# A change to a kernel

A Trainium2 kernel in raw Bass. Each change is traced through the code before it is run; then its result is given, and at the end why.

## The inputs

From the reference program:

~~~python
D_MODEL = 1024
BATCH = 1
SEQ = 256
DEPTH = 1
HEAD_DIM = 64
N_HEADS_MOBA = 8
N_HEADS_FOX = 8
MOBA_WIDTH = N_HEADS_MOBA * HEAD_DIM
FOX_WIDTH = N_HEADS_FOX * HEAD_DIM
MIX_WIDTH = MOBA_WIDTH + FOX_WIDTH
IN_WIDTH = 3 * MOBA_WIDTH + 3 * FOX_WIDTH + N_HEADS_FOX
MOBA_BLOCK = 256
MOBA_TOPK = 3
MOBA_QCHUNK = 64
FOX_QBLOCK = 128
N_BUCKETS = 32
MAX_DISTANCE = 128
N_MEM = 256
XATTN_HEADS = 4
XATTN_HEAD_DIM = D_MODEL // XATTN_HEADS
PEER_HEADS = 8
PEER_NKEYS = 128
PEER_N_EXPERTS = PEER_NKEYS * PEER_NKEYS
PEER_TOPK = 16
PEER_DKEY = 128
PEER_TOKEN_CHUNK = 128
EPS = 1e-6
NEG_INF = -1e30
kernel_name = "hymba_moba_fox_peer_layer"
_drawn_inputs = setup_inputs
def setup_inputs(seed: int = 0) -> dict:
    key = jax.random.key(seed)
    ks = jax.random.split(key, 24)
    nrm = lambda k, shape, s: jax.random.normal(k, shape, jnp.float32) * s
    gain = lambda k, shape: 1.0 + 0.01 * jax.random.normal(k, shape, jnp.float32)
    L = DEPTH
    return {
        "x": nrm(ks[0], (BATCH, SEQ, D_MODEL), 1.0),
        "mem": nrm(ks[1], (BATCH, N_MEM, D_MODEL), 1.0),
        "norm_mix": gain(ks[2], (L, D_MODEL)),
        "w_in": nrm(ks[3], (L, D_MODEL, IN_WIDTH), D_MODEL ** -0.5),
        "b_forget": 2.0 + 0.1 * jax.random.normal(ks[4], (L, N_HEADS_FOX), jnp.float32),
        "rel_bias": nrm(ks[5], (N_BUCKETS, N_HEADS_MOBA), 0.5),
        "g_moba_out": gain(ks[6], (L, MOBA_WIDTH)),
        "g_fox_out": gain(ks[7], (L, FOX_WIDTH)),
        "w_out": nrm(ks[8], (L, MIX_WIDTH, D_MODEL), MIX_WIDTH ** -0.5),
        "norm_xattn": gain(ks[9], (L, D_MODEL)),
        "norm_mem": gain(ks[10], (L, D_MODEL)),
        "w_xq": nrm(ks[11], (L, D_MODEL, D_MODEL), D_MODEL ** -0.5),
        "w_xk": nrm(ks[12], (L, D_MODEL, D_MODEL), D_MODEL ** -0.5),
        "w_xv": nrm(ks[13], (L, D_MODEL, D_MODEL), D_MODEL ** -0.5),
        "w_xo": nrm(ks[14], (L, D_MODEL, D_MODEL), D_MODEL ** -0.5),
        "norm_ffn": gain(ks[15], (L, D_MODEL)),
        "w_peer_query": nrm(ks[16], (L, D_MODEL, PEER_HEADS * PEER_DKEY), D_MODEL ** -0.5),
        "peer_subkeys_1": nrm(ks[17], (L, PEER_HEADS, PEER_NKEYS, PEER_DKEY // 2), (PEER_DKEY // 2) ** -0.5),
        "peer_subkeys_2": nrm(ks[18], (L, PEER_HEADS, PEER_NKEYS, PEER_DKEY // 2), (PEER_DKEY // 2) ** -0.5),
        "peer_expert_down": nrm(ks[19], (L, PEER_N_EXPERTS, D_MODEL), D_MODEL ** -0.5),
        "peer_expert_up": nrm(ks[20], (L, PEER_N_EXPERTS, D_MODEL), PEER_HEADS ** -0.5),
        "norm_final": gain(ks[21], (D_MODEL,)),
    }
def setup_inputs(seed=0):
    import zlib
    import numpy as np
    out = dict(_drawn_inputs(seed))
    spreads = {}
    factors = {'norm_mix': 3.129,
     'g_moba_out': 5.164,
     'g_fox_out': 5.415,
     'norm_xattn': 8.0,
     'norm_mem': 8.0,
     'norm_ffn': 35.944,
     'norm_final': 30.019}
    for name, (base, spread) in spreads.items():
        noise = np.random.default_rng([zlib.crc32(name.encode()), seed]).standard_normal(out[name].shape)
        drawn = base * np.exp(spread * noise) if base else spread * noise
        out[name] = __import__('jax').numpy.asarray(drawn.astype(out[name].dtype))
    for name, factor in factors.items():
        out[name] = (out[name] * factor).astype(out[name].dtype)
    return out
~~~

## The kernel

This version passes the check below. Parts that the changes do not touch are left out, as marked.

~~~python
import math
from contextlib import ExitStack
import numpy as np
import concourse.bass as bass
from concourse import mybir
P = 128
D = 1024
SEQ = 256
T = SEQ // P
M = 256
KC = D // P
HD = 64
NH = 8
BLK = 512
XH_N, XHD = 4, 256
PH, PK = 8, 16
NKEY = 128
# ... lines 18 to 24 stand in the diff
GPT = PH * GPH
FDIST = 384
def bucket_rows():
    max_exact = N_BUCKETS // 2
    rows = np.zeros((N_BUCKETS + 1, FDIST), np.float32)
    for m in range(FDIST):
# ... lines 31 to 36 left out
            b = min(max_exact + int(math.log(d / max_exact) / math.log(MAX_DISTANCE / max_exact)
                                    * (N_BUCKETS - max_exact)), N_BUCKETS - 1)
# ... lines 39 to 45 stand in the diff
    blocks = []
    for name, cols in (("w_xk", 2), ("w_xv", 2), ("w_in", 6), ("w_out", 2), ("w_xq", 2), ("w_xo", 2),
# ... lines 48 to 53 stand in the diff
            out += [("S", t, h)]
        for h in range(lo, hi):
            out += [("PT", t, h)]
            if h + 2 < hi:
                out += [("S", t, h + 2)]
            if h > lo:
                out += [("O", t, h - 1)]
        return out + [("O", t, hi - 1)]
    def xheads(t):
        out = [("xS", t, 0), ("xS", t, 1)]
        for h in range(XH_N):
            out += [("xnorm", t, h), ("xPT", t, h)]
            if h + 2 < XH_N:
                out += [("xS", t, h + 2)]
# ... lines 68 to 85 stand in the diff
    main += [("xT", 0, 0), ("xT", 0, 1), ("xq", 0, 0), ("xq", 0, 1), ("o_scale", 1, 0)]
# ... lines 87 to 93 stand in the diff
        slots += [(12 + 4 * h, ("xS", 1, h)), (15 + 4 * h, ("xnorm", 1, h)), (16 + 4 * h, ("xPT", 1, h)),
                  (19 + 4 * h, ("xO", 1, h))]
    slots += [(34, ("xo", 1, 0)), (37, ("xo", 1, 1)), (40, ("root_p", 1, 0)), (41, ("scale_p", 1, 0)),
              (42, ("pT", 1, 0)), (42, ("pT", 1, 1)), (45, ("wq", 1, 0)), (48, ("wq", 1, 1)),
              (51, ("sc", 1, 0)), (51, ("sc", 1, 1)), (54, ("sc", 1, 2)), (54, ("sc", 1, 3))]
# ... lines 99 to 109 left out
    TOP_AT = {1: "keys", 2: "sums", 3: "experts"}
# ... lines 111 to 114 left out
    VN = {key: n for n, key in enumerate(v_jobs)}
    AN = {key: n for n, key in enumerate(a_jobs)}
    ctx = ExitStack()
    with ctx:
        def sb(name, shape, dt=f32):
            return ctx.enter_context(nc.sbuf_tensor(name, shape, dt))
        def pb(name, shape, dt=f32):
# ... lines 122 to 142 stand in the diff
        Pr = sb("probs", [P, 2, SEQ])
        PT = sb("probs_t", [P, 2, SEQ])
        skT = sb("subkeys_t", [P, PH, NKEY])
# ... lines 146 to 151 stand in the diff
        eps = sb("eps", [P, 1])
        nmx = sb("neg_max", [P, 2])
        rsum = sb("row_sum", [P, T, 2 * NH])
        rinv = sb("row_inv", [P, T, 2 * NH])
# ... lines 156 to 178 left out
        diag = sb("diag", [P, DEPTH, U, P])
        small = diag[0:NH, :, :, :].rearrange("p a b x -> p a (b x)")
# ... lines 181 to 202 stand in the diff
        hp = pb("h_psum", [P, D])
        v_full, v_free = sem("v_full"), sem("v_free")
        a_full, a_free = sem("a_full"), sem("a_free")
        ld_x = [sem(f"ld_x{t}") for t in range(T)]
        ld_mem = [sem(f"ld_mem{m}") for m in range(2)]
# ... lines 208 to 221 stand in the diff
        top_in, top_exp, idx_ready = sem("top_in"), sem("top_e"), sem("idx_ready")
        go_dn = [sem(f"go_dn{i}") for i in range(DEPTH)]
        go_up = [sem(f"go_up{i}") for i in range(DEPTH)]
        dn_in = [sem(f"dn_in{i}") for i in range(DEPTH * U)]
        up_in = [sem(f"up_in{i}") for i in range(DEPTH * U)]
        dot_done, gelu_done, diag_done, up_used = (sem("dot_done"), sem("gelu_done"), sem("diag_done"),
                                                   sem("up_used"))
        dve_ch = sem("dve_ch")
        w_done, hp_ready, top_ch = sem("w_done"), sem("hp_ready"), sem("top_ch")
        y_out, out_ready, out_done = sem("y_out"), sem("out_ready"), sem("out_done")
# ... lines 232 to 237 left out
        SN = {key[1:]: n for n, key in enumerate(st for st in main if st[0] == "S")}
# ... lines 239 to 242 left out
        MEMT = [K[:, m, :, :] for m in range(2)]
        block = ctx.enter_context(nc.Block())
        @block.sync
        def _(sp):
# ... lines 247 to 250 left out
            def load_block(n):
                name, b = blocks[n]
                if n >= W_SLOTS:
                    sp.wait_ge(*used_up(*blocks[n - W_SLOTS]))
                src = A[name][0].rearrange("(k p) c -> p k c", p=P)[:, :, b * BLK:(b + 1) * BLK]
                sp.dma_start(W[:, n % W_SLOTS, :].rearrange("p (k c) -> p k c", k=KC), src)\
                    .then_inc(w_full[n % W_SLOTS], 16)
            for m in range(2):
                sp.dma_start(QKVB[:, m, :], A["mem"][0, m * P:(m + 1) * P, :]).then_inc(ld_mem[m], 16)
            for t in range(T):
                sp.dma_start(X[t], A["x"][0, t * P:(t + 1) * P, :]).then_inc(ld_x[t], 16)
            for n in range(W_SLOTS):
                load_block(n)
            sp.wait_ge(a_free, AN[("bias", 0, 0)] + 1)
            sp.dma_start(bias_scratch, brow.unsqueeze(1).broadcast_to([NH, P, FDIST])).then_inc(brow_out, 16)
            load_block(W_SLOTS)
            sp.wait_ge(brow_out, 16)
            for h in range(NH):
                toeplitz = bass.AP(tensor=bias_scratch.tensor, offset=h * P * FDIST + P - 1,
# ... lines 270 to 277 stand in the diff
            sp.dma_start(gfin, A["norm_final"].rearrange("(a d) -> a d", a=1).broadcast_to([P, D]))\
                .then_inc(ld_gfin, 16)
            for t in range(T):
                sp.wait_ge(out_ready, t + 1)
                sp.dma_start(out[0, t * P:(t + 1) * P, :], YS[t]).then_inc(out_done, 16)
            sp.wait_ge(out_done, 16 * T)
        @block.gpsimd
        def _(pool):
            def link(ins, n):
                ins.then_inc(pool_ch, 1)
                pool.wait_ge(pool_ch, n)
            link(pool.memset(ident[:], 0.0), 1)
            pool.affine_select(out=ident[:], in_=ident[:], compare_op=ALU.not_equal, fill=1.0, base=0,
                               pattern=[[-1, P]], channel_multiplier=1).then_inc(id_ready, 1)
            pool.memset(relb[:], 1.0).then_inc(rel_one, 1)
            pool.memset(eps[:], EPS).then_inc(eps_ready, 1)
            link(pool.memset(FM[:], 0.0), 2)
            pool.affine_select(out=FM[:], in_=FM[:], compare_op=ALU.is_ge, fill=NEG, base=P,
# ... lines 296 to 306 stand in the diff
                for u in range(U):
                    pool.indirect_dma_start(DN[par * U + u], None, down_rows,
# ... lines 309 to 330 left out
        def _(act):
            for r, (name, n) in enumerate((("norm_mix", 8), ("g_moba_out", 4), ("g_fox_out", 4),
                                           ("norm_xattn", 8), ("norm_mem", 8))):
                lo = (0, 8, 12, 16, 24)[r]
                act.dma_start(grow[lo:lo + n, :], A[name][0].rearrange("(k p) -> k p", p=P)).then_inc(ld_gain, 16)
# ... lines 336 to 344 stand in the diff
            norm_n = [0]
            def root(key, src, junk, width):
# ... lines 347 to 350 left out
                nc.scalar.activation(stat[:, n:n + 1], stat[:, n:n + 1], ACT.Sqrt, bias=eps[:, 0:1],
                                     scale=1.0 / width).then_inc(sq_done, 1)
            def job(key):
                act.wait_ge(a_full, AN[key] + 1)
# ... lines 355 to 360 stand in the diff
                elif name == "root_h":
                    act.wait_ge(ld_x[t], 16)
                    act.wait_ge(sq_done, 2)
                    root(key, X[t], V[:, t, :], D)
                elif name == "bias":
                    src = job(key)
                    act.copy(brow, src[0:NH, 0:FDIST]).then_inc(a_free, 1)
                elif name == "mK":
                    src = job(key)
                    act.copy(KM[:, 4 * t + 2 * i:4 * t + 2 * i + 2, :],
# ... lines 371 to 377 stand in the diff
                    act.wait_ge(fe1, 1)
                    nc.scalar.activation(small[:, 2, :], small[:, 2, :], ACT.Ln).then_inc(fl, 1)
# ... lines 380 to 386 stand in the diff
                                src[:, :].rearrange("p (c t x) -> p c t x", c=2, t=2),
                                HD ** -0.5 if b % 3 == 0 else 1.0).then_inc(a_free, 1)
                elif name == "S":
                    n, nk = SN[(t, i)], (t + 1) * P
                    act.wait_ge(v_free, VN[key] + 1)
                    if n >= 2:
                        prev = [k for k, v in SN.items() if v == n - 2][0]
                        act.wait_ge(a_full, AN[("PT",) + prev] + 1)
                    nc.scalar.activation(Pr[:, n % 2, 0:nk], Ssb[:, n % 2, 0:nk], ACT.Exp,
                                         bias=nmx[:, n % 2:n % 2 + 1], scale=-1.0,
                                         accum_out=rsum[:, t, i:i + 1]).then_inc(p_ready, 1)
                elif name == "PT":
                    src, n, nk = job(key), SN[(t, i)], (t + 1) * P
                    act.copy(PT[:, n % 2, 0:nk], src[:, 0:nk]).then_inc(a_free, 1)
# ... lines 401 to 403 left out
                elif name == "root_x":
                    act.wait_ge(v_free, VN[("wout", t, 1)] + 1)
                    root(key, X[t], XS[:, :], D)
                elif name == "xq":
                    src = job(key)
                    act.mul(XQ[:, 4 * i:4 * i + 4, :], src[:, :].rearrange("p (c x) -> p c x", c=4),
                            XHD ** -0.5).then_inc(a_free, 1)
                elif name == "xS":
# ... lines 412 to 414 left out
                    nc.scalar.activation(Pr[:, n % 2, :], src[:, 0:M], ACT.Exp, bias=nmx[:, n % 2:n % 2 + 1],
                                         accum_out=xsum[:, n % 2:n % 2 + 1]).then_inc(a_free, 1)
                elif name == "xPT":
                    src = job(key)
                    act.copy(PT[:, i % 2, :], src[:, 0:M]).then_inc(a_free, 1)
                elif name == "root_p":
                    act.wait_ge(v_free, VN[("xo", t, 1)] + 1)
# ... lines 422 to 427 stand in the diff
                    src = job(key)
                    dst = SALL[t].rearrange("p (h s x) -> p h s x", s=2, x=NKEY)
                    act.copy(dst[:, 4 * (i // 2):4 * (i // 2) + 4, i % 2, :],
                             src[:, :].rearrange("p (h x) -> p h x", h=4)).then_inc(a_free, 1)
            def top_softmax(H):
                act.wait_ge(top_in, H + 1)
                nc.scalar.activation(texp[:], tv[:], ACT.Exp, bias=tneg[:, 0:1], accum_out=tsum[:, 0:1])\
                    .then_inc(top_exp, 1)
            def stage_down(rest):
                par, H3, k = rest % DEPTH, rest // GPH % 3, rest % GPH
                nc.scalar.activation(ixd[:, par, :], IDX[:, H3, k * U:(k + 1) * U], ACT.Copy)\
                    .then_inc(go_dn[par], 1)
            def stage_up(rest):
                par, H3, k = rest % DEPTH, rest // GPH % 3, rest % GPH
                nc.scalar.activation(ixu[:, par, :], IDX[:, H3, k * U:(k + 1) * U], ACT.Copy)\
                    .then_inc(go_up[par], 1)
            def group(H, g, rest, left=GPT):
# ... lines 445 to 447 left out
                if left >= 3:
                    if k == GPH - 3:
                        act.wait_ge(idx_ready, H + 2)
                    stage_down(rest + 3)
                if left >= 2:
                    if not isinstance(g, int) or g >= 1:
                        act.wait_ge(up_used, g)
                    stage_up(rest + 2)
# ... lines 456 to 467 stand in the diff
                    step(*st)
                if TOP_AT.get(g % GPH) == "sums":
                    top_softmax(g // GPH + 1)
# ... lines 471 to 487 left out
        def _(dve):
            chain = [0]
            def link(ins):
                ins.then_inc(dve_ch, 1)
                chain[0] += 1
                dve.wait_ge(dve_ch, chain[0])
            def job(key):
                dve.wait_ge(v_full, VN[key] + 1)
                return vb[VN[key] % 2]
# ... lines 497 to 501 left out
            def gained(key, half, dst, c0):
                src = job(key)
                gain = gcol[:, c0 + 4 * half:c0 + 4 * half + 4].unsqueeze(2).broadcast_to([P, 4, P])
                nc.vector.tensor_tensor(dst[:, 4 * half:4 * half + 4, :],
                                        src[:, :].rearrange("p (c x) -> p c x", c=4),
# ... lines 507 to 512 stand in the diff
                    dve.wait_ge(v_free, VN[key] + 1)
                elif name == "scale_m":
                    r = rstd(("root_m", 0, i))
                    nc.vector.tensor_scalar(MEM[i], MEM[i], r, None, ALU.mult).then_inc(xs_done, 1)
                elif name == "scale_h":
                    r = rstd(("root_h", t, 0))
                    nc.vector.tensor_scalar(V[:, t, :], X[t], r, None, ALU.mult).then_inc(xs_done, 1)
                elif name == "memT":
# ... lines 521 to 533 stand in the diff
                    link(nc.vector.tensor_scalar(small[:, 1, :], small[:, 0, :], 0.0, None, ALU.min))
                    nc.vector.scalar_tensor_tensor(out=small[:, 2, :], in0=small[:, 1, :], scalar=2.0,
                                                   in1=small[:, 0, :], op0=ALU.mult, op1=ALU.subtract)\
                        .then_inc(fz, 1)
                elif name == "fsum":
# ... lines 539 to 541 left out
                    link(nc.vector.tensor_tensor(small[:, 0, :], small[:, 2, :], small[:, 1, :], ALU.subtract))
                    nc.vector.tensor_tensor_scan(small[:, 1, :], small[:, 0, :], small[:, 0, :], 0.0,
                                                 ALU.add, ALU.bypass).then_inc(nc_ready, 1)
# ... lines 545 to 552 stand in the diff
                                                src[:, :].rearrange("p (c t x) -> p c t x", c=2, t=2),
                                                HD ** -0.5 if b % 3 == 0 else 1.0, None, ALU.mult)\
                            .then_inc(v_free, 1)
                elif name == "S":
                    n, nk = SN[(t, i)], (t + 1) * P
                    src = job(key)
                    if n == 0:
                        dve.wait_ge(ld_bias, 16 * NH)
                        dve.wait_ge(fm_ready, 1)
# ... lines 562 to 564 left out
                    nc.vector.tensor_tensor_reduce(out=Ssb[:, n % 2, 0:nk], in0=src[:, 0:nk], in1=add,
                                                   scale=-1.0, scalar=3e38, op0=ALU.add, op1=ALU.min,
                                                   accum_out=nmx[:, n % 2:n % 2 + 1]).then_inc(v_free, 1)
# ... lines 568 to 577 left out
                elif name == "o_scale":
                    for g in range(2):
                        r = rstd(("o_root", t, g))
                        part = HTpage[t][:, g * BLK:(g + 1) * BLK]
# ... lines 582 to 588 left out
                elif name in ("wout", "xo"):
                    src = job(key)
                    part = X[t][:, i * BLK:(i + 1) * BLK]
# ... lines 592 to 597 left out
                elif name == "xS":
                    n = t * XH_N + i
                    dve.wait_ge(a_full, AN[key] + 1)
                    nc.vector.tensor_reduce(nmx[:, n % 2:n % 2 + 1], ab[AN[key] % 2][:, 0:M], AX.X,
                                            ALU.max, negate=True).then_inc(xmax, 1)
                elif name == "xnorm":
                    n = t * XH_N + i
                    dve.wait_ge(a_free, AN[("xS", t, i)] + 1)
                    link(nc.vector.reciprocal(xinv[:, n % 2:n % 2 + 1], xsum[:, n % 2:n % 2 + 1]))
                    nc.vector.tensor_scalar(Pr[:, n % 2, :], Pr[:, n % 2, :], xinv[:, n % 2:n % 2 + 1], None,
                                            ALU.mult).then_inc(xp, 1)
                elif name == "xO":
                    src = job(key)
                    nc.vector.tensor_copy(XQ[:, 2 * i:2 * i + 2, :],
# ... lines 612 to 620 stand in the diff
                                          src[:, :].rearrange("p (c x) -> p c x", c=4)).then_inc(v_free, 1)
            top_n = [0]
# ... lines 623 to 628 left out
            def top_keys(scores):
                top_n[0] = 0
                after(t_mark(nc.vector.tensor_copy(sc[:, :, :].rearrange("p a x -> p (a x)"), scores)))
                for rnd in range(2):
                    lo = 8 * rnd
# ... lines 634 to 645 left out
            def top_sums():
                for rnd in range(2):
                    lo = 8 * rnd
# ... lines 649 to 675 left out
            def top_part(part, H, H3, scores):
                if part == "keys":
                    top_keys(scores)
                elif part == "sums":
                    top_sums()
                elif part == "experts":
                    top_experts(H, H3)
            def static_scores(H):
                return SALL[H // PH][:, (H % PH) * 2 * NKEY:(H % PH + 1) * 2 * NKEY]
# ... lines 685 to 700 left out
            def start_tile(t):
                nc.vector.tensor_copy(hp[:, :], XS[:, :]).then_inc(hp_ready, 1)
                dve.wait_ge(hp_ready, t + 1)
# ... lines 704 to 706 left out
            def finish(t):
                r = rstd(("root_y", t, 0))
                dve.wait_ge(ld_gfin, 16)
                nc.vector.scalar_tensor_tensor(out=YS[t], in0=YS[t], scalar=r, in1=gfin,
# ... lines 711 to 721 stand in the diff
                for st in after_group(g, False):
                    step(*st)
                if g == GPT - GPH:
                    dve.wait_ge(a_free, AN[("sc", 1, 3)] + 1)
# ... lines 726 to 743 left out
        def _(pe):
# ... lines 745 to 749 left out
            def a_job(key):
                n = AN[key]
                if n >= 2:
                    pe.wait_ge(a_free, n - 1)
                return ab[n % 2]
            def weights(name, b):
                n = BN[(name, b)]
                pe.wait_ge(w_full[n % W_SLOTS], 16 * (n // W_SLOTS + 1))
                return wblk(name, b)
            def transposes(key, rows, half):
                bank = v_job(key)
                for c in range(4):
                    k = 4 * half + c
                    ins = nc.tensor.transpose(bank[:, c * P:(c + 1) * P], rows[:, k * P:(k + 1) * P], ident[:, :])
                ins.then_inc(v_full, 1)
            def product(bank, lo, n, lhs, rhs, chunks=KC):
# ... lines 766 to 773 stand in the diff
                    pe.wait_ge(id_ready, 1)
                    pe.wait_ge(ld_gain, 16 * 5)
                    bank = v_job(key)
                    nc.tensor.transpose(bank[:, 0:32], grow[:, :], ident[0:32, 0:32]).then_inc(v_full, 1)
                elif name == "memT":
                    pe.wait_ge(xs_done, XN[("scale_m", 0, t)])
                    transposes(key, MEM[t], i)
                elif name == "hT":
                    pe.wait_ge(xs_done, XN[("scale_h", t, 0)])
                    transposes(key, V[:, t, :], i)
                elif name == "skT":
                    pe.wait_ge(ld_sk, 32)
                    transposes(key, sk_nat.rearrange("p h x -> p (h x)"), i)
                elif name == "bias":
                    pe.wait_ge(ld_rel, 32)
                    bank = a_job(key)
# ... lines 790 to 835 stand in the diff
                    n = SN[(t, i)]
                    pe.wait_ge(p_ready, n + 1)
                    bank = a_job(key)
# ... lines 839 to 841 left out
                    ins.then_inc(a_full, 1)
                elif name == "O":
                    n = SN[(t, i)]
                    pe.wait_ge(a_free, AN[("PT", t, i)] + 1)
                    if t and i % NH == 0:
                        pe.wait_ge(o_raw, 2 * (t - 1) + i // NH + 1)
# ... lines 848 to 855 left out
                elif name == "wout":
                    w = weights("w_out", i)
                    pe.wait_ge(v_free, VN[("oT", t, 1)] + 1)
                    bank = v_job(key)
# ... lines 860 to 863 left out
                elif name == "xq":
                    w = weights("w_xq", i)
                    pe.wait_ge(v_free, VN[("xT", t, 1)] + 1)
                    bank = a_job(key)
# ... lines 868 to 870 left out
                elif name == "xS":
                    pe.wait_ge(a_free, AN[("xq", t, 1)] + 1)
                    bank = a_job(key)
                    product(bank, 0, M, lambda j: XQ[:, 2 * i + j, :], lambda j: KM[:, 2 * i + j, :], 2)\
                        .then_inc(a_full, 1)
                elif name == "xPT":
                    n = t * XH_N + i
                    pe.wait_ge(xp, n + 1)
                    bank = a_job(key)
# ... lines 880 to 883 left out
                elif name == "xO":
                    pe.wait_ge(a_free, AN[("xPT", t, i)] + 1)
                    bank = v_job(key)
                    for c in range(2):
                        cc = i * XHD + c * P
                        ins = product(bank, c * P, P, lambda j: VM[:, j, cc:cc + P],
                                      lambda j: PT[:, i % 2, j * P:(j + 1) * P], 2)
                    ins.then_inc(v_full, 1)
                elif name == "xo":
                    w = weights("w_xo", i)
                    pe.wait_ge(v_free, VN[("xO", t, XH_N - 1)] + 1)
                    bank = v_job(key)
                    product(bank, 0, BLK, lambda k: XQ[:, k, :], lambda k: w[:, k, :]).then_inc(v_full, 1)
                elif name == "pT":
                    pe.wait_ge(xs_done, XN[("scale_p", t, 0)])
# ... lines 899 to 901 left out
                elif name == "wq":
                    w = weights("w_peer_query", i)
                    pe.wait_ge(v_free, VN[("pT", t, 1)] + 1)
                    bank = a_job(key)
                    for c in range(4):
                        ins = product(bank, c * P, P, lambda k: w[:, k, c * P:(c + 1) * P], lambda k: HT[t][:, k, :])
                    ins.then_inc(a_full, 1)
                elif name == "sc":
                    pe.wait_ge(a_free, AN[("wq", t, 1)] + 1)
                    bank = a_job(key)
                    quad, lo = i // 2, (i % 2) * HD
                    for hh in range(4):
                        h = 4 * quad + hh
                        ins = nc.tensor.matmul(bank[:, hh * NKEY:(hh + 1) * NKEY], QR[t][lo:lo + HD, h, :],
                                               skT[lo:lo + HD, h, :], start=True, stop=True)
                    ins.then_inc(a_full, 1)
            def y_start(t):
# ... lines 919 to 956 left out
    for key, a in arrays.items():
# ... lines 958 to 963 left out
~~~

## The check

Each version is built for the chip and then run in the instruction-level simulator with its race detector on. The run must end, and the outputs must be finite and agree with the reference within bounds. A version can fail by a data race, a semaphore race, a deadlock, NaN or inf, wrong values, a read of memory that it has not written, or a refusal by the build. The simulator fills memory that was never written with NaN and refuses most reads of bytes that still belong to an earlier tile.

## Change 1, to the kernel above

~~~diff
--- before.py
+++ after.py
@@ -18,7 +18,8 @@
 N_BUCKETS, MAX_DISTANCE = 32, 128
 EPS = 1e-6
 NEG = -1e30
-W_SLOTS = 7
+W_SLOTS = 6
+HC = BLK // 2
 U = 2
 DEPTH = 3
 GPH = PK // U
@@ -39,7 +40,7 @@
         rows[b, m] = 1.0
     return rows
 def hybrid_layer(nc, A, out, bias_scratch):
-    f32, i32, u32 = mybir.dt.float32, mybir.dt.int32, mybir.dt.uint32
+    f32, i32, u32, f32r = mybir.dt.float32, mybir.dt.int32, mybir.dt.uint32, mybir.dt.float32r
     ALU, ACT, AX = mybir.AluOpType, mybir.ActivationFunctionType, mybir.AxisListType
     down_rows = A["peer_expert_down"].rearrange("l e d -> (l e) d")
     up_rows = A["peer_expert_up"].rearrange("l e d -> (l e) d")
@@ -48,6 +49,8 @@
                        ("w_peer_query", 2)):
         blocks += [(name, b) for b in range(cols)]
     BN = {key: n for n, key in enumerate(blocks)}
+    halves = [(name, b, i) for name, b in blocks if name in ("w_xk", "w_xv", "w_in") for i in range(2)]
+    HN = {key: q for q, key in enumerate(halves)}
     def heads(t, lo, hi):
         out = []
         for h in range(lo, min(lo + 2, hi)):
@@ -68,18 +71,24 @@
             if h > 0:
                 out += [("xO", t, h - 1)]
         return out + [("xO", t, XH_N - 1)]
+    def half_job(q):
+        name, b, i = halves[q]
+        return {"w_xk": ("mK", b, i), "w_xv": ("mV", b, i), "w_in": ("winv" if i == 0 else "wina", b, i)}[name]
+    def projections(lo, hi):
+        out = []
+        for q in range(lo, hi):
+            out += [("split", q + 2, 0)] if q + 2 < len(halves) else []
+            out += [half_job(q)]
+        return out
     main = [("gains", 0, 0), ("root_m", 0, 0), ("root_m", 0, 1), ("root_h", 0, 0), ("root_h", 1, 0),
             ("scale_m", 0, 0), ("scale_m", 0, 1), ("memT", 0, 0), ("memT", 0, 1), ("memT", 1, 0), ("memT", 1, 1),
-            ("scale_h", 0, 0), ("scale_h", 1, 0), ("mK", 0, 0), ("mK", 0, 1)]
+            ("m_parts", 0, 0), ("split", 0, 0), ("split", 1, 0),
+            ("scale_h", 0, 0), ("scale_h", 1, 0)] + projections(0, 1)
     main += [("hT", t, i) for t in range(T) for i in range(2)]
-    main += [("bias", 0, 0), ("mK", 1, 0), ("mK", 1, 1)] + [("mV", b, m) for b in range(2) for m in range(2)]
-    main += [("forget", 0, 0), ("skT", 0, 0), ("skT", 0, 1)]
-    for b in range(6):
-        main += [("winv", b, 0), ("wina", b, 1)]
-        if b == 0:
-            main += [("fsum", 0, 0)]
+    main += [("h_parts", 0, 0)] + projections(1, 2) + [("bias", 0, 0)] + projections(2, 8) + [("forget", 0, 0)]
+    main += projections(8, 10) + [("fsum", 0, 0)] + projections(10, len(halves))
     main += heads(0, 0, 2 * NH) + [("o_out", 0, 0), ("o_out", 0, 1), ("o_root", 0, 0), ("o_root", 0, 1)]
-    main += [("S", 1, 0), ("S", 1, 1), ("o_scale", 0, 0)] + heads(1, 0, NH)[2:]
+    main += [("S", 1, 0), ("S", 1, 1), ("skT", 0, 0), ("skT", 0, 1), ("o_scale", 0, 0)] + heads(1, 0, NH)[2:]
     main += [("oT", 0, 0), ("oT", 0, 1), ("wout", 0, 0), ("wout", 0, 1), ("root_x", 0, 0)]
     main += [("S", 1, NH), ("S", 1, NH + 1), ("scale_x", 0, 0)] + heads(1, NH, 2 * NH)[2:]
     main += [("o_out", 1, 0), ("o_out", 1, 1), ("o_root", 1, 0), ("o_root", 1, 1)]
@@ -87,7 +96,8 @@
     xh = xheads(0)
     main += xh[:2] + [("oT", 1, 0), ("oT", 1, 1)] + xh[2:5] + [("wout", 1, 0)] + xh[5:]
     main += [("xo", 0, 0), ("xo", 0, 1), ("root_p", 0, 0), ("wout", 1, 1), ("scale_p", 0, 0), ("pT", 0, 0),
-             ("pT", 0, 1), ("y_start", 0, 0), ("wq", 0, 0), ("wq", 0, 1)] + [("sc", 0, i) for i in range(4)]
+             ("pT", 0, 1), ("y_start", 0, 0), ("start", 0, 0), ("wq", 0, 0), ("sc", 0, 0), ("sc", 0, 1),
+             ("wq", 0, 1), ("top", 0, 0), ("sc", 0, 2), ("sc", 0, 3)]
     slots = [(1, ("root_x", 1, 0)), (2, ("scale_x", 1, 0)), (3, ("xT", 1, 0)), (3, ("xT", 1, 1)),
              (6, ("xq", 1, 0)), (9, ("xq", 1, 1))]
     for h in range(XH_N):
@@ -122,21 +132,29 @@
             return ctx.enter_context(nc.psum_tensor(name, shape, dt))
         def sem(name):
             return ctx.enter_context(nc.semaphore(name))
+        first = ExitStack()
+        with first:
+            W_r, SPARE_r, QKVB_r, XH_r, SG_r = [
+                first.enter_context(nc.sbuf_tensor(name + "_r", shape, f32r))
+                for name, shape in (("weights", [P, W_SLOTS, KC * BLK]), ("spare", [P, 4, D]), ("qkvb", [P, 8, D]),
+                                    ("x_and_h", [P, T, 2, D]), ("scaled_gffn", [P, 2, D]))]
         W = sb("weights", [P, W_SLOTS, KC * BLK])
+        SPARE = sb("spare", [P, 4, D])
         QKVB = sb("qkvb", [P, 8, D])
+        XH = sb("x_and_h", [P, T, 2, D])
+        SG = sb("scaled_gffn", [P, 2, D])
         Q = QKVB[:, 0:2, :].rearrange("p t (c x) -> p t c x", c=KC)
         K = QKVB[:, 2:4, :].rearrange("p t (c x) -> p t c x", c=KC)
         V = QKVB[:, 4:6, :]
         B = QKVB[:, 6:8, :].rearrange("p a (h x) -> p (a h) x", h=4)
-        XH = sb("x_and_h", [P, T, 2, D])
         X = [XH[:, t, 0, :] for t in range(T)]
         HTpage = [XH[:, t, 1, :] for t in range(T)]
         HT = [h.rearrange("p (c x) -> p c x", c=KC) for h in HTpage]
         KM = sb("mem_k", [P, KC, M])
         VM = sb("mem_v", [P, 2, D])
-        XS = sb("scaled", [P, D])
+        XS = SG[:, 0, :]
         XQ = XS[:, :].rearrange("p (c x) -> p c x", c=KC)
-        gffn = sb("gffn", [P, D])
+        gffn = SG[:, 1, :]
         ident = sb("ident", [P, P])
         FM = sb("fox_mask", [P, SEQ])
         Ssb = sb("s_sb", [P, 2, SEQ])
@@ -146,6 +164,8 @@
         grow = sb("gain_rows", [32, P])
         gcol = sb("gain_cols", [P, 32])
         wf = sb("w_forget", [P, KC, NH])
+        wfh = sb("w_forget_high", [P, KC, NH], f32r)
+        wfl = sb("w_forget_low", [P, KC, NH], f32r)
         bf = sb("b_forget_col", [NH, 1])
         relb = sb("rel_rows", [N_BUCKETS + 1, NH])
         stat = sb("stat", [P, 16])
@@ -181,22 +201,29 @@
         cand = Ssb[:, 0, :]
         sc = Ssb[:, 1, :].rearrange("p (a x) -> p a x", a=2)
         DN = [QKVB[:, i, :] for i in range(DEPTH * U)]
-        free_slot = BN[("w_out", 1)] % W_SLOTS
-        UPB = [W[:, free_slot, i * D:(i + 1) * D] for i in range(4)]
+        UPB = [SPARE[:, i, :] for i in range(4)]
         UPB += [QKVB[:, i, :] for i in (6, 7)]
         def wslot(name, b):
             return BN[(name, b)] % W_SLOTS
         def wblk(name, b):
             return W[:, wslot(name, b), :].rearrange("p (k c) -> p k c", k=KC)
         SALL = [XH[:, 0, :, :].rearrange("p a x -> p (a x)"), W[:, wslot("w_xq", 1), 0:2 * D]]
-        QR = [W[:, free_slot, 0:D].rearrange("p (h x) -> p h x", h=PH),
+        QR = [XS[:, :].rearrange("p (h x) -> p h x", h=PH),
               W[:, wslot("w_xq", 0), 0:D].rearrange("p (h x) -> p h x", h=PH)]
         gfin = W[:, wslot("w_xo", 0), 0:D]
         sk_nat = gffn[:, :].rearrange("p (h x) -> p h x", h=PH)
-        sel = gffn
         brow = Pr[0:NH, :, :].rearrange("p a x -> p (a x)")[:, 0:FDIST]
         onehot = Ssb[0:N_BUCKETS + 1, :, :].rearrange("p a x -> p (a x)")[:, 0:FDIST]
         YS = X
+        WH_r = [SPARE_r[:, 2 * i:2 * i + 2, :].rearrange("p a x -> p (a x)").rearrange("p (k c) -> p k c", k=KC)
+                for i in range(2)]
+        HH_r = SG_r[:, :, :]
+        H_whole, HL_r = XH[:, :, 1, :], XH_r[:, :, 1, :]
+        MH_r = QKVB_r[:, 0:2, :]
+        M_whole, ML_r = QKVB[:, 2:4, :], QKVB_r[:, 2:4, :]
+        def half_block(q, of):
+            wname, b, half = halves[q]
+            return of[:, wslot(wname, b), :].rearrange("p (k c) -> p k c", k=KC)[:, :, half * HC:(half + 1) * HC]
         vb = [pb(f"v_bank{i}", [P, BLK]) for i in range(2)]
         ab = [pb(f"a_bank{i}", [P, BLK]) for i in range(2)]
         y = pb("y", [P, D])
@@ -208,14 +235,15 @@
         ld_gain, ld_sk, ld_rel, ld_wf, ld_gffn, ld_gfin = (sem("ld_gain"), sem("ld_sk"), sem("ld_rel"),
                                                            sem("ld_wf"), sem("ld_gffn"), sem("ld_gfin"))
         w_full = [sem(f"w_full{i}") for i in range(W_SLOTS)]
-        id_ready, fm_ready, rel_one, sel_ready, io_ready = (sem("id_ready"), sem("fm_ready"), sem("rel_one"),
-                                                            sem("sel_ready"), sem("io_ready"))
+        id_ready, fm_ready, rel_one, io_ready = sem("id_ready"), sem("fm_ready"), sem("rel_one"), sem("io_ready")
         pool_ch, eps_ready = sem("pool_ch"), sem("eps_ready")
         sum_done = sem("sum_done")
         sq_done = sem("sq_done")
         xs_done = sem("xs_done")
         brow_out, ld_bias = sem("brow_out"), sem("ld_bias")
         fz, fe, fe1, fl, nc_ready = sem("fz"), sem("fe"), sem("fe1"), sem("fl"), sem("nc_ready")
+        high_ready, low_ready = sem("high_ready"), sem("low_ready")
+        mh_ready, ml_ready, hh_ready, hl_ready = sem("mh_ready"), sem("ml_ready"), sem("hh_ready"), sem("hl_ready")
         p_ready, o_full = sem("p_ready"), sem("o_full")
         o_raw = sem("o_raw")
         xmax, xp = sem("xmax"), sem("xp")
@@ -270,8 +298,13 @@
                                    ap=[[FDIST - 1, P], [1, SEQ]])
                 sp.dma_start(B[:, h, :], toeplitz).then_inc(ld_bias, 16)
             for n in range(W_SLOTS + 1, len(blocks)):
-                if n == len(blocks) - 1:
-                    sp.wait_ge(v_full, VN[("S", 1, 2 * NH - 1)] + 1)
+                if n == BN[("w_peer_query", 0)]:
+                    sp.wait_ge(a_full, AN[("wina", 5, 1)] + 1)
+                    sp.wait_ge(v_full, VN[("winv", 5, 0)] + 1)
+                    for half, name in enumerate(("peer_subkeys_1", "peer_subkeys_2")):
+                        sp.dma_start(sk_nat[:, :, half * HD:(half + 1) * HD], A[name][0].rearrange("h n d -> n h d"))\
+                            .then_inc(ld_sk, 16)
+                    sp.wait_ge(v_full, VN[("skT", 0, 1)] + 1)
                     sp.dma_start(gffn[:, :], A["norm_ffn"][0:1, :].broadcast_to([P, D])).then_inc(ld_gffn, 16)
                 load_block(n)
             sp.wait_ge(v_full, VN[("xo", 1, 0)] + 1)
@@ -296,11 +329,6 @@
                                pattern=[[-1, SEQ]], channel_multiplier=1).then_inc(fm_ready, 1)
             pool.iota(iota16[:], [[1, PK]], base=0, channel_multiplier=0,
                       allow_small_or_imprecise_dtypes=True).then_inc(io_ready, 1)
-            pool.wait_ge(v_free, VN[("skT", 0, 1)] + 1)
-            link(pool.memset(sel[0:NH, :], 0.0), 3)
-            sv = sel[0:NH, :].rearrange("p (h x) -> p h x", h=NH)
-            pool.affine_select(out=sv, in_=sv, compare_op=ALU.not_equal, fill=1.0, base=0,
-                               pattern=[[-1, NH], [0, P]], channel_multiplier=1).then_inc(sel_ready, 1)
             def group(par):
                 pool.wait_ge(go_dn[par], 1)
                 pool.sem_clear(go_dn[par])
@@ -336,9 +364,6 @@
             act.wait_ge(rel_one, 1)
             act.dma_start(relb[0:N_BUCKETS, :], A["rel_bias"]).then_inc(ld_rel, 16)
             act.dma_start(onehot, A["bucket_rows"]).then_inc(ld_rel, 16)
-            for half, name in enumerate(("peer_subkeys_1", "peer_subkeys_2")):
-                act.dma_start(sk_nat[:, :, half * HD:(half + 1) * HD], A[name][0].rearrange("h n d -> n h d"))\
-                    .then_inc(ld_sk, 16)
             act.dma_start(bf[:, :], A["b_forget"][0].rearrange("(h a) -> h a", a=1)).then_inc(ld_wf, 16)
             act.dma_start(wf[:, :, :], A["w_in"][0].rearrange("(k p) c -> p k c", p=P)[:, :, 6 * BLK:6 * BLK + NH])\
                 .then_inc(ld_wf, 16)
@@ -355,6 +380,13 @@
                 return ab[AN[key] % 2]
             def step(name, t, i):
                 key = (name, t, i)
+                if name == "top":
+                    top_softmax(0)
+                    act.wait_ge(idx_ready, 1)
+                    for g in range(3):
+                        stage_down(g)
+                        if g < 2:
+                            stage_up(g)
                 if name == "root_m":
                     act.wait_ge(ld_mem[i], 16)
                     root(key, MEM[i], V[:, i, :], D)
@@ -371,7 +403,26 @@
                              src[:, :].rearrange("p (c x) -> p c x", c=2)).then_inc(a_free, 1)
                 elif name == "mV":
                     src = job(key)
-                    act.copy(VM[:, i, t * BLK:(t + 1) * BLK], src[:, :]).then_inc(a_free, 1)
+                    act.copy(VM[:, :, t * BLK + i * HC:t * BLK + (i + 1) * HC],
+                             src[:, :].rearrange("p (m c) -> p m c", m=2)).then_inc(a_free, 1)
+                elif name == "m_parts":
+                    act.wait_ge(v_free, VN[("memT", 1, 1)] + 1)
+                    act.copy(MH_r, M_whole).then_inc(mh_ready, 1)
+                elif name == "h_parts":
+                    act.wait_ge(v_free, VN[("hT", 1, 1)] + 1)
+                    act.copy(HH_r, H_whole).then_inc(hh_ready, 1)
+                elif name == "split":
+                    wname, b, half = halves[t]
+                    n = BN[(wname, b)]
+                    act.wait_ge(w_full[n % W_SLOTS], 16 * (n // W_SLOTS + 1))
+                    if t >= 2:
+                        used = half_job(t - 2)
+                        act.wait_ge(v_full if used[0] == "winv" else a_full,
+                                    (VN if used[0] == "winv" else AN)[used] + 1)
+                    act.copy(WH_r[t % 2], half_block(t, W)).then_inc(high_ready, 1)
+                elif name == "forget":
+                    act.wait_ge(ld_wf, 32)
+                    act.copy(wfh[:, :, :], wf[:, :, :]).then_inc(hh_ready, 1)
                 elif name == "fsum":
                     act.wait_ge(fz, 1)
                     nc.scalar.activation(small[:, 2, :], small[:, 2, :], ACT.Exp).then_inc(fe, 1)
@@ -380,7 +431,8 @@
                 elif name == "wina":
                     src, b = job(key), t
                     if b in (2, 5):
-                        act.copy(V[:, 1, (b // 3) * BLK:(b // 3 + 1) * BLK], src[:, :]).then_inc(a_free, 1)
+                        act.copy(V[:, :, (b // 3) * BLK + HC:(b // 3 + 1) * BLK],
+                                 src[:, :].rearrange("p (t c) -> p t c", t=T)).then_inc(a_free, 1)
                     else:
                         dst = (Q if b % 3 == 0 else K)[:, :, (b // 3) * 4 + 2:(b // 3) * 4 + 4, :]
                         act.mul(dst.rearrange("p t c x -> p c t x"),
@@ -422,6 +474,8 @@
                     root(key, X[t], XS[:, :], D)
                 elif name == "wq":
                     src = job(key)
+                    if t == 0:
+                        act.wait_ge(hp_ready, 1)
                     act.copy(QR[t][:, 4 * i:4 * i + 4, :], src[:, :].rearrange("p (c x) -> p c x", c=4))\
                         .then_inc(a_free, 1)
                 elif name == "sc":
@@ -456,12 +510,6 @@
             act.wait_ge(eps_ready, 1)
             for st in main:
                 step(*st)
-            top_softmax(0)
-            act.wait_ge(idx_ready, 1)
-            for g in range(3):
-                stage_down(g)
-                if g < 2:
-                    stage_up(g)
             for g in range(GPT):
                 group(g // GPH, g, g)
                 for st in after_group(g, False):
@@ -507,6 +555,13 @@
                                         gain, ALU.mult).then_inc(v_free, 1)
             def step(name, t, i):
                 key = (name, t, i)
+                if name == "start":
+                    start_tile(0)
+                elif name == "top":
+                    dve.wait_ge(io_ready, 1)
+                    dve.wait_ge(a_free, AN[("sc", 0, 1)] + 1)
+                    for part in TOP_AT.values():
+                        top_part(part, 0, 0, static_scores(0))
                 if name == "gains":
                     src = job(key)
                     nc.vector.tensor_copy(gcol[:, :], src[:, 0:32]).then_inc(v_free, 1)
@@ -521,13 +576,24 @@
                     gained(key, i, MEMT[t], 24)
                 elif name == "hT":
                     gained(key, i, HT[t], 0)
+                elif name == "m_parts":
+                    dve.wait_ge(mh_ready, 1)
+                    nc.vector.tensor_tensor(ML_r, M_whole, MH_r.bitcast(f32), ALU.subtract).then_inc(ml_ready, 1)
+                elif name == "h_parts":
+                    dve.wait_ge(hh_ready, 1)
+                    nc.vector.tensor_tensor(HL_r, H_whole, HH_r.bitcast(f32), ALU.subtract).then_inc(hl_ready, 1)
+                elif name == "split":
+                    dve.wait_ge(high_ready, t + 1)
+                    nc.vector.tensor_tensor(half_block(t, W_r), half_block(t, W), WH_r[t % 2].bitcast(f32),
+                                            ALU.subtract).then_inc(low_ready, 1)
                 elif name == "skT":
                     src = job(key)
                     nc.vector.tensor_copy(skT[:, 4 * i:4 * i + 4, :], src[:, :].rearrange("p (c x) -> p c x", c=4))\
                         .then_inc(v_free, 1)
                 elif name == "forget":
-                    src = job(key)
-                    dve.wait_ge(ld_wf, 32)
+                    dve.wait_ge(hh_ready, 2)
+                    nc.vector.tensor_tensor(wfl[:, :, :], wf[:, :, :], wfh[:, :, :].bitcast(f32), ALU.subtract).then_inc(hl_ready, 1)
+                    src = job(key)
                     nc.vector.tensor_scalar(small[:, 0, :], src[0:NH, 0:SEQ], bf[:, 0:1], None, ALU.add)\
                         .then_inc(v_free, 1)
                     dve.wait_ge(v_free, VN[key] + 1)
@@ -545,8 +611,8 @@
                 elif name == "winv":
                     src, b = job(key), t
                     if b in (2, 5):
-                        nc.vector.tensor_copy(V[:, 0, (b // 3) * BLK:(b // 3 + 1) * BLK], src[:, :])\
-                            .then_inc(v_free, 1)
+                        nc.vector.tensor_copy(V[:, :, (b // 3) * BLK:(b // 3) * BLK + HC],
+                                              src[:, :].rearrange("p (t c) -> p t c", t=T)).then_inc(v_free, 1)
                     else:
                         dst = (Q if b % 3 == 0 else K)[:, :, (b // 3) * 4:(b // 3) * 4 + 2, :]
                         nc.vector.tensor_scalar(dst.rearrange("p t c x -> p c t x"),
@@ -612,9 +678,9 @@
                                           src[:, 0:2 * P].rearrange("p (c x) -> p c x", c=2)).then_inc(v_free, 1)
                 elif name == "scale_p":
                     r = rstd(("root_p", t, 0))
-                    link(nc.vector.tensor_scalar(XS[:, :], X[t], r, None, ALU.mult))
                     dve.wait_ge(ld_gffn, 16)
-                    nc.vector.tensor_tensor(XS[:, :], XS[:, :], gffn[:, :], ALU.mult).then_inc(xs_done, 1)
+                    nc.vector.scalar_tensor_tensor(out=XS[:, :], in0=X[t], scalar=r, in1=gffn[:, :],
+                                                   op0=ALU.mult, op1=ALU.mult).then_inc(xs_done, 1)
                 elif name == "pT":
                     src = job(key)
                     nc.vector.tensor_copy(HT[t][:, 4 * i:4 * i + 4, :],
@@ -711,11 +777,7 @@
                                                op0=ALU.mult, op1=ALU.mult).then_inc(out_ready, 1)
             for st in main:
                 step(*st)
-            dve.wait_ge(io_ready, 1)
             dve.wait_ge(a_free, AN[("sc", 0, 3)] + 1)
-            for part in TOP_AT.values():
-                top_part(part, 0, 0, static_scores(0))
-            start_tile(0)
             for g in range(GPT):
                 H = g // GPH
                 group(H % 3, g % GPH, *flat_group(H, g % GPH))
@@ -766,8 +828,31 @@
                 for k in range(chunks):
                     ins = nc.tensor.matmul(bank[:, lo:lo + n], lhs(k), rhs(k), start=(k == 0), stop=(k == chunks - 1))
                 return ins
-            def h_both(k):
-                return XH[:, :, 1, k * P:(k + 1) * P]
+            def split_product(bank, lo, n, a_high, a_low, b_high, b_low):
+                for k in range(KC):
+                    for p, (a, b) in enumerate(((a_high, b_high), (a_high, b_low), (a_low, b_high))):
+                        ins = nc.tensor.matmul(bank[:, lo:lo + n], a(k), b(k),
+                                               start=(k == 0 and p == 0), stop=(k == KC - 1 and p == 2))
+                return ins
+            def h_high(k):
+                return HH_r[:, :, k * P:(k + 1) * P]
+            def h_low(k):
+                return HL_r[:, :, k * P:(k + 1) * P]
+            def mem_high(k):
+                return MH_r[:, :, k * P:(k + 1) * P]
+            def mem_low(k):
+                return ML_r[:, :, k * P:(k + 1) * P]
+            def half_product(bank, q, high, low, rows):
+                w_low, w_high = half_block(q, W_r), WH_r[q % 2]
+                pe.wait_ge(low_ready, q + 1)
+                for c in range(2):
+                    if rows:
+                        ins = split_product(bank, c * HC, HC, lambda k: high(k)[:, c, :], lambda k: low(k)[:, c, :],
+                                            lambda k: w_high[:, k, :], lambda k: w_low[:, k, :])
+                    else:
+                        ins = split_product(bank, c * SEQ, SEQ, lambda k: w_high[:, k, c * P:(c + 1) * P],
+                                            lambda k: w_low[:, k, c * P:(c + 1) * P], high, low)
+                return ins
             def step(name, t, i):
                 key = (name, t, i)
                 if name == "gains":
@@ -790,46 +875,31 @@
                     nc.tensor.matmul(bank[0:NH, 0:FDIST], relb[:, :], onehot, start=True, stop=True)\
                         .then_inc(a_full, 1)
                 elif name == "mK":
-                    w = weights("w_xk", t)
-                    pe.wait_ge(v_free, VN[("memT", 1, 1)] + 1)
-                    bank = a_job(key)
-                    for c in range(2):
-                        cc = (2 * i + c) * P
-                        ins = product(bank, c * M, M, lambda k: w[:, k, cc:cc + P], lambda k: K[:, :, k, :])
-                    ins.then_inc(a_full, 1)
+                    pe.wait_ge(ml_ready, 1)
+                    half_product(a_job(key), HN[("w_xk", t, i)], mem_high, mem_low, False).then_inc(a_full, 1)
                 elif name == "mV":
-                    w = weights("w_xv", t)
-                    bank = a_job(key)
-                    product(bank, 0, BLK, lambda k: MEMT[i][:, k, :], lambda k: w[:, k, :]).then_inc(a_full, 1)
+                    half_product(a_job(key), HN[("w_xv", t, i)], mem_high, mem_low, True).then_inc(a_full, 1)
                 elif name == "forget":
-                    pe.wait_ge(v_free, VN[("hT", 1, 1)] + 1)
-                    pe.wait_ge(ld_wf, 32)
+                    pe.wait_ge(hl_ready, 2)
                     bank = v_job(key)
-                    product(bank[0:NH, :], 0, SEQ, lambda k: wf[:, k, :], h_both).then_inc(v_full, 1)
+                    split_product(bank[0:NH, :], 0, SEQ, lambda k: wfh[:, k, :], lambda k: wfl[:, k, :],
+                                  h_high, h_low).then_inc(v_full, 1)
                 elif name in ("winv", "wina"):
-                    w = weights("w_in", t)
-                    pe.wait_ge(v_free, VN[("hT", 1, 1)] + 1)
+                    pe.wait_ge(hl_ready, 1)
                     bank, full = (v_job(key), v_full) if name == "winv" else (a_job(key), a_full)
-                    if t in (2, 5):
-                        ins = product(bank, 0, BLK, lambda k: HT[i][:, k, :], lambda k: w[:, k, :])
-                    else:
-                        for c in range(2):
-                            cc = (2 * i + c) * P
-                            ins = product(bank, c * SEQ, SEQ, lambda k: w[:, k, cc:cc + P], h_both)
-                    ins.then_inc(full, 1)
+                    half_product(bank, HN[("w_in", t, i)], h_high, h_low, t in (2, 5)).then_inc(full, 1)
                 elif name == "S":
                     if SN[(t, i)] == 0:
                         pe.wait_ge(a_free, AN[("wina", 5, 1)] + 1)
                         pe.wait_ge(v_free, VN[("winv", 5, 0)] + 1)
                         pe.wait_ge(nc_ready, 1)
-                        pe.wait_ge(sel_ready, 1)
                     nk = (t + 1) * P
                     bank = v_job(key)
                     lo, c = (i % 2) * HD, i // 2
                     ins = nc.tensor.matmul(bank[:, 0:nk], Q[lo:lo + HD, t, c, :], K[lo:lo + HD, 0:t + 1, c, :],
                                            start=True, stop=i < NH)
                     if i >= NH:
-                        ins = nc.tensor.matmul(bank[:, 0:nk], sel[0:NH, (i - NH) * P:(i - NH + 1) * P],
+                        ins = nc.tensor.matmul(bank[:, 0:nk], ident[0:NH, i - NH:i - NH + 1].broadcast_to([NH, P]),
                                                small[:, 1, 0:nk], start=False, stop=True)
                     ins.then_inc(v_full, 1)
                 elif name == "PT":
~~~

### Trace

1. Hunks in order.
- Constants: `W_SLOTS` 7 to 6, new `HC` = 256.
- `halves`, `HN`, `half_job`, `projections`: a new main order; `mK`, `mV`, `winv`, `wina` work on half blocks; `skT` moves after `S(1,1)`.
- The tail of main becomes `y_start, start, wq00, sc00, sc01, wq01, top, sc02, sc03`.
- Memory: f32r twins allocated and released under `first`, then `W`, `SPARE`, `QKVB`, `XH`, `SG` in the same order; `XS` and `gffn` become halves of `SG`; new `wfh`, `wfl`.
- `UPB` moves to `SPARE`, `QR[0]` to `XS`; `sel` is dropped; new semaphores for high and low parts.
- SP: sub-key loads and `gffn` load before block 16. Pool: `sel` removed.
- ACT: `top`, `m_parts`, `h_parts`, `split`, `forget`, a `hp_ready` wait in `wq`.
- DVE: the same names, plus `start` and a fused `scale_p`.
- PE: `split_product`, `half_product`, `ident` in place of `sel`. The PE `sc` branch is in no hunk.

2. Do the twins cover the same bytes? Both lists are weights, spare, qkvb, x_and_h, scaled_gffn, with equal shapes and 4-byte types, and the first list is released before the second is made. They coincide if the allocator is a stack; its code is not printed. Growth in space: weights lose 16 KiB, spare adds 16 KiB, `SG` equals the old `XS` plus `gffn`, and `wfh` with `wfl` add 512 bytes. No sum is made here.

3. Mem parts. `M_whole` is QKVB pages 2 and 3, where `gained` puts `MEMT`. ACT waits `v_free` of `memT(1,1)`, then writes `MH_r` into pages 0 and 1. Those pages held the loaded `mem`, whose transposes had ended, since DVE freed their banks. DVE waits `mh_ready` 1, and subtracts in place into `ML_r`. PE waits `ml_ready` 1. Every matmul operand is written under an f32r name before it is read. Pages 0 to 3 are later overwritten as `Q` and `K` by `winv(0,0)` onwards, whose product follows every `mK` and `mV` on PE. Closed.

4. H parts. ACT waits `hT(1,1)`, writes `HH_r` (all of `SG`), and increments `hh_ready`. DVE subtracts into `HL_r`, giving `hl_ready` 1. `forget` makes `hh_ready` 2 and `hl_ready` 2, and PE waits for 2 there. The sub-keys now overwrite page 1 of `SG` only after `a_full` of `wina(5,1)` and `v_full` of `winv(5,0)`, when no product reads `HH_r` any more. Closed.

5. Split ring, by hand. `split` 0 and 1 wait only on `w_full[0]` and write `WH_r[0]` and `WH_r[1]`. `split` 2 waits `a_full` of `half_job(0)` = `mK(0,0)`. PE issues that after `low_ready` 1, which DVE gives at `split` 0. Middle trip, q = 9: `split` 11 waits on `half_job(9)` = `wina(0,0+1)`, and stands before it in ACT's order; PE needs `hl_ready` 1, `low_ready` 10, which DVE gives at `split` 9, and older frees of the bank two jobs earlier. Last, q = 19: no `split` 21 or 22 exists, since `halves` has 20 entries. Can ACT and PE wait on each other here? No: the product never needs the `split` two places later.

6. Half shapes. `rows` true: `bank[:, c*256:(c+1)*256]` holds token page c against 256 columns, and ACT stores `VM[:, :, t*BLK + i*HC ...]` with `(m c)`. That agrees. `rows` false: two chunks of 128 columns by 256 tokens, as before, with `(2 * i + c) * P` reproduced by `half * HC`. Values hold.

7. Weight ring of 6. Blocks: `w_in` 4 to 9, `w_out` 10 and 11, `w_xq` 12 and 13, `w_xo` 14 and 15, query 16 and 17. Query block 0 takes slot 4 after `w_out` 0, and block 1 takes slot 5 after `w_out` 1. Main puts `wout(1,0)` and `wout(1,1)` before `wq00`. `used_up` is left out, but its keys still exist. The sub-key load stands before block 16 and waits on nothing later than `winv(5,0)` and `wina(5,1)`; then SP waits on `skT(0,1)`, which comes with the second tile's first scores. No cycle.

8. `sel` against `ident`. `ident[0:NH, i - NH:i - NH + 1]` broadcast over 128 columns is the unit vector of the head in each column, so the product copies row `i - NH` of `small[:, 1, :]` to all partitions, as the old `sel` did. `id_ready` was awaited by PE at `gains`. Closed on value. Whether a later Pool `link` uses number 4 cannot be seen, as those lines are left out.

9. `QR[0]` on `XS`. `wq00` on ACT waits `hp_ready` 1, which `start_tile(0)` raises after copying `XS` to `hp`. DVE reaches `start` before any `wq` work. PE's `pT` reads of `XS` ended before the `wq00` product. Closed.

10. `sc` writes on `SALL[0]`. It covers `X[0]` and the `HT[0]` page. `sc00` and `sc01` write elements 0 to 1023, `X[0]` only. `wq01` still reads `HT[0]`, elements 1024 to 2047, so the early stores do not harm it. The reordering is sound as to data. What about the waits?

11. PE at `sc00`, unchanged text: `pe.wait_ge(a_free, AN[("wq", t, 1)] + 1)`. With t = 0 this names `wq01`. Main now runs `("wq", 0, 0), ("sc", 0, 0), ("sc", 0, 1), ("wq", 0, 1)`. Let `wq00` have number n. In main's order `sc00` is n + 1, `sc01` n + 2, `wq01` n + 3. So PE waits for `a_free` of n + 4.

12. Who could supply it? `a_free` rises by one per ACT bank job. By then the jobs up to `wq00` are copied out, giving n + 1. The next increment would come from ACT's `sc00`, which waits in `job` for `a_full` of n + 2. That is raised by the PE `sc00` matmuls, behind the wait. `wq01` is later in PE's own stream, and PE cannot reach it. The building of `a_jobs` is left out; if `wq01` had number n + 1 instead, the wait would ask n + 2 and still lack one.

13. Can another engine break it? DVE runs `top`, whose `dve.wait_ge(a_free, AN[("sc", 0, 1)] + 1)` needs n + 3, and stops too. DVE never increments `a_free` in any printed line. ACT's `top` stands after `wq01` in its stream. Pool waits on `go_dn`, given by ACT later. SP ends at later waits. Everything stops.

14. For tile 1 the slots give `wq` at 45 and 48 and `sc` at 51 and 54, so there the wait is met; only tile 0 was interleaved.

15. Weighing. The stall at `sc00` occurs on every schedule. Earlier risks are the f32r twins over released tensors and the zero-step stationary operand; steps 2 to 8 found no race or wrong value there, though the allocator and the builder's checks are not shown. The forecast is a hang on PE at the first `sc`, with ACT and DVE stopped behind it.

Verdict before the run: it deadlocks (chance of passing: 3 in 100).

### Result

The version deadlocked.

~~~text
DeadlockException: Deadlock detected!
simulate(): machine quiescent with 19 timeline(s) still parked — deadlock:
  core 0 I-104: parked on SemWait { wait: SyncWait { sync_type: semaphore, id: 100, ant_name: Some("v_full"), wait_mode: sem_ge_imm, wait_value: Some(75), wait_reg: None }, receive_overhead_ns: 0 }
  core 0 I-131: parked on SemWait { wait: SyncWait { sync_type: semaphore, id: 150, ant_name: Some("go_dn0"), wait_mode: sem_ge_imm, wait_value: Some(1), wait_reg: None }, receive_overhead_ns: 8 }
  core 0 I-1596: parked on SemWait { wait: SyncWait { sync_type: semaphore, id: 103, ant_name: Some("a_free"), wait_mode: sem_ge_imm, wait_value: Some(60), wait_reg: None }, receive_overhead_ns: 7 }
[cut]
~~~

## Trying a fix

Steps 10 to 13 found it. `a_free` 60 is DVE's `top` wait on `sc01`; `v_full` 75 is SP's on `xo(1,0)`, `go_dn0` Pool's. PE's `sc00` wait, recounted as 61 with `a_free` at 58, is not among the printed lines, which are cut.

~~~diff
--- before.py
+++ after.py
@@ -978,5 +978,5 @@
                     ins.then_inc(a_full, 1)
                 elif name == "sc":
-                    pe.wait_ge(a_free, AN[("wq", t, 1)] + 1)
+                    pe.wait_ge(a_free, AN[("wq", t, i // 2)] + 1)
                     bank = a_job(key)
                     quad, lo = i // 2, (i % 2) * HD
~~~

`sc` reads heads `4 * (i // 2)` onward, which `wq` of index `i // 2` stores. So `sc00` and `sc01` now wait for 58, already reached, and `sc02` and `sc03` still wait for `wq01`. ACT's `wq01` store may overlap the early `sc` reads of `QR[0]`, but on other heads. The main risk is a fault hidden behind the stall, in left-out lines of the top-k or group code; the printed uses of `XS`, `SPARE` and `QKVB` look ordered. Chance of passing: 87 in 100.

The patched version passed the check.

The run confirms the cause and that no second fault was hidden behind the stall in the simulator; no chip ran it. The patch cures the fault: each `sc` waits for the `wq` copy that fills the heads it reads, and the interleaving stays. Moving `("wq", 0, 1)` ahead of `("sc", 0, 0)` in `main` would also serve, but gives up that interleaving. The 61 and 58 rest on the left-out building of `a_jobs`. The overlap allowed for above does not arise: ACT stores `wq01` only after it has copied out `sc00` and `sc01`, and those copies wait for the matmuls that read `QR[0]`.

## Why change 1 failed

A wait must not need work that stands behind it on its own queue: engines run in parallel, but each follows its own stream. Before the change both `wq` jobs of a tile stood ahead of every `sc`, so waiting for the second was safe. A chip would hang as well, since the Trainium skill's page on debugging hangs lists unsatisfiable semaphore waits as a cause (not run).

The trace in hindsight. Steps 11 and 12 decided it: PE's wait of n + 4 against a supply of n + 1; they hold. The numbering of `a_jobs` rested on left-out lines, as step 12 said; with n = 57, step 13's n + 3 for DVE is the printed 60, so the message agrees with a count in main's order. The printed 75 counts V-bank jobs and says nothing of `a_jobs`. Step 2 left the allocator open, and step 15 the f32r twins and the zero-step `ident` operand. The patched version keeps both and passes, so the check accepts them there; for a chip that is not run.

To carry over. When jobs of one stream are interleaved differently, recheck each unchanged wait: nothing that its count needs, directly or through another engine, may stand behind the wait in the waiter's own stream, and the count must still cover the job whose data is read.
